# A change to a kernel

A Trainium2 kernel in raw Bass. Each change is traced through the code before it is run; then its result is given, and at the end why.

## The inputs

From the reference program:

~~~python
D_MODEL = 2048
BATCH = 1
SEQ = 512
DEPTH = 1
CTX_LEN = 256
GRID_W = 64
EPS = 1e-6
MIX_W = D_MODEL
HY_W = D_MODEL // 4
MLA_HEADS = 8
MLA_DN = 128
MLA_DR = 64
MLA_DV = 128
MLA_W = MLA_HEADS * MLA_DV
Q_RANK = D_MODEL // 4
KV_RANK = D_MODEL // 8
POOL_W = D_MODEL // 4
POOL_WINDOWS = (2, 4, 8, 16)
N_POOL_GROUPS = len(POOL_WINDOWS)
POOL_GROUP = POOL_W // N_POOL_GROUPS
SHORT_CONV = 3
FILTER_EMB = 33
FILTER_BANDS = (FILTER_EMB - 1) // 2
FILTER_HIDDEN = 64
DECAY_TARGET = 1e-2
FAST_DECAY = 0.3
SLOW_DECAY = 1.5
ROPE_BASE = 10000.0
Q_BLOCK = 128
ATTN_SCALE = (MLA_DN + MLA_DR) ** -0.5
OFF_HY = 0
OFF_HY_G = OFF_HY + 3 * HY_W
OFF_Q = OFF_HY_G + HY_W
OFF_KV = OFF_Q + Q_RANK
OFF_KR = OFF_KV + KV_RANK
OFF_MLA_G = OFF_KR + MLA_DR
OFF_POOL = OFF_MLA_G + MLA_W
OFF_POOL_G = OFF_POOL + POOL_W
N_IN = OFF_POOL_G + POOL_W
kernel_name = "hybrid_hyena_mla_pool_prefix_dit"
~~~

The reference program's inputs, by name, type and shape:

~~~text
x: float32 [1, 512, 2048]
c: float32 [1, 2048]
ctx: float32 [1, 256, 2048]
c_ctx: float32 [2048]
norm_g: float32 [1, 2048]
w_ada: float32 [1, 2048, 6144]
b_ada: float32 [1, 6144]
w_in: float32 [1, 2048, 4928]
hy_conv_w: float32 [1, 3, 1536]
hy_conv_b: float32 [1, 1536]
hf_w1: float32 [1, 33, 64]
hf_b1: float32 [1, 64]
hf_freq: float32 [1, 64]
hf_w2: float32 [1, 64, 64]
hf_b2: float32 [1, 64]
hf_w3: float32 [1, 64, 2048]
hy_bias: float32 [1, 2, 512]
q_norm_g: float32 [1, 512]
w_uq: float32 [1, 512, 1536]
kv_norm_g: float32 [1, 256]
w_ukv: float32 [1, 256, 2048]
w_pool: float32 [1, 4, 128, 128]
pool_scale: float32 [1, 512]
w_out: float32 [1, 2048, 2048]
final_norm_g: float32 [2048]
~~~

## The kernel

This version passes the check below. Parts that the changes do not touch are left out, as marked.

~~~python
import math
from contextlib import ExitStack
import numpy as np
import concourse.bass as bass
from concourse import mybir
F32 = mybir.dt.float32
F32R = mybir.dt.float32r
ALU = mybir.AluOpType
ACT = mybir.ActivationFunctionType
AX = mybir.AxisListType
P = 128
D = 2048
KT = D // P
L = 512
LC = 256
LK = L + LC
EPS = 1e-6
HEADS, DN, DR, DV = 8, 128, 64, 128
SCALE = (DN + DR) ** -0.5
HF = L // 2
P_BSH, P_BSC, P_NG = 0, 16, 32
P_CW, P_CB, P_HB, P_QG, P_KG, P_PS = 48, 84, 96, 104, 108, 110
N_PAR = 114
T_POOL, T_Q = 13, 17
U_KV = 21 * L
U_COLS = U_KV + 3 * LK
A_TILES = 5
B_GROUPS = 17
CH = 4
KW = 3
TF, TC = (4, 20), (9, 25)
NEIGHBOURS = (5, 6, 8, 8, 10, 10, 18, 19, 26, 26, 30, 34)
GATES = 39
# ... lines 34 to 39 stand in the diff
    return (k - EARLY) % KT
def block_at(p):
    return (p + EARLY) % KT
CHUNKS = [(1, 0, 0), (1, 1, 0), (1, 0, 1), (1, 1, 1)] + [(u, b, c) for u, b in (
    (7, 0), (6, 0), (4, 0), (2, 0), (2, 1), (7, 1), (6, 1), (4, 1), (5, 0), (5, 1), (3, 0), (3, 1)) for c in range(2)]
BANKS = {1: (0, 2), 2: (0, 2), 7: (4, 0), 4: (4, 0), 6: (6, 2), 5: (6, 2), 3: (6, 2)}
SIDES = (1, 7, 6, 4, 2, 5, 3)
PLACE = {1: 0, 7: 1, 6: 2, 4: 3, 2: 0, 5: 0, 3: 3}
ENDS = ((2, 0), (3, 0), (0, 0), (1, 0), (0, 1), (1, 1), (2, 1), (3, 1), (2, 2), (3, 2), (2, 3), (3, 3), (0, 2), (1, 2), (0, 3), (1, 3))
LAST_TOKENS = (2, 3, 0, 1)
def chunk_of(u, b, c):
    return CHUNKS.index((u, b, c))
def ended(tok, b):
    return ENDS.index((tok, b)) + 1
SUMS = (5, 7, 6, 4)
SUM_SLOTS, SUM_POOLS, SUM_STEPS = (8, 10, 12, 14, 16, 18, 24, 26, 28, 30, 32, 34, 36), (), (1, 2, 4, 5, 7, 8, 10, 11, 13, 14, 16, 17, 19, 20, 21, 22, 23, 25, 26)
N_RAW, N_HIGH = 4, 3
MAGIC = 1.5 * 2.0 ** 23
TWO_PI = (6.28125, 0.0019340515136719, 1.2556659e-06)
PI_MAX = 3.1415925
def backbone(nc, mem, t, out):
    U, UG, at = mem["U"], mem["UG"], mem["at"]
    ident, ones, eps = mem["ident"], mem["ones"], mem["eps"]
    with ExitStack() as ctx:
        def alloc(name, cols, dt=F32):
            return ctx.enter_context(nc.sbuf_tensor(name, [P, cols], dt))
        def sem(name):
            return ctx.enter_context(nc.semaphore(name))
        first_in, silu_c = alloc("first_in", 2 * KT + 131 + N_PAR + 2), alloc("silu_c", 2 * KT)
        cond, hf = first_in[:, 0:2 * KT], first_in[:, 2 * KT:2 * KT + 131]
        par, comb = first_in[:, 2 * KT + 131:2 * KT + 131 + N_PAR], first_in[:, 2 * KT + 131 + N_PAR:]
        mod, scale_bias = alloc("mod", 4 * KT), alloc("scale_bias", KT)
        nrm, small, shift_cols = alloc("nrm", 8), alloc("hy_small", 8), alloc("shift_cols", 8)
        psum = ctx.enter_context(nc.psum_tensor("pp", [P, 8, 512], F32))
        ps = [psum[:, i, :] for i in range(8)]
        AW = A_TILES * P
        FREE = 43.75
        h_hi, h_lo = at("h_hi", FREE, KT * L, F32R), at("h_lo", FREE + 16, KT * L, F32R)
        wb_hi = at("w_hi", FREE + 32, 2 * 1024, F32R)
        wb_raw, wb_lo = at("w_raw", FREE + 36, KW * 1024), at("w_lo", FREE + 36, KW * 1024, F32R)
        TAB, TMP = FREE + 42, FREE + 54
        c_in_place, tmp, rstd, rstd_c = at("c_raw", TAB, KT * LC), at("h_tmp", TAB + 8, 2 * LK), at("rstd", TAB + 11, L), at("rstd_c", TMP, LC)
# ... lines 82 to 88 stand in the diff
        wa_hi, wa_lo = at("wa_hi", 36.5, 2 * AW, F32R), at("wa_lo", 39, 2 * AW, F32R)
        fwd_hi, fwd_raw, fwd_lo = at("fwd_hi", TAB, 1536, F32R), at("fwd_raw", TAB + 4, 1536), at("fwd_lo", TAB + 4, 1536, F32R)
        inv_hi, inv_raw, inv_lo = at("inv_hi", TAB + 3, L, F32R), at("inv_raw", TAB + 7, L), at("inv_lo", TAB + 7, L, F32R)
        by_time = [at(f"y_by_time{x}", p, L) for x, p in enumerate((TAB + 8, TAB + 10))]
        last_hi, last_raw, last_lo = at("last_hi", 42.75, 256, F32R), at("last_raw", 43.25, 256), at("last_lo", 43.25, 256, F32R)
        T = at("temps", TMP, 5 * L)
        K = at("spectrum", 8, 8 * L)
        Z = at("z_spec", 24, 4 * L)
        h2 = at("filter_hidden", 28, L, F32R)
        steps_ = at("filter_steps", FREE, 4 * L)
        feats, arg, turns = steps_[0:33, 0:L], steps_[0:64, L:2 * L], steps_[0:64, 3 * L:4 * L]
        sines = (steps_[0:64, 2 * L:3 * L], at("filter_sine", 42.75, L)[0:64, :])
        tap_hi, tap_lo = at("tap_hi", 29, 4 * L, F32R), at("tap_lo", 33, 4 * L, F32R)
        g_hi, g_lo = at("g_hi", 29, 4 * L, F32R), at("g_lo", 33, 4 * L, F32R)
        w3_raw, w3_lo, w3_hi = at("w3_raw", 0, 2 * L), at("w3_lo", 0, 2 * L, F32R), at("w3_hi", 2, 2 * L, F32R)
        zt_hi, zt_lo = at("zt_hi", 0, 2 * L, F32R), at("zt_lo", 2, 2 * L, F32R)
        gate_raw, gate_acc = at("w_gate_raw", TAB, 4096), at("gate_acc", TAB + 8, 2048)
        gate_hi, gate_lo = at("gate_hi", TAB, 2048, F32R), at("gate_lo", TAB + 8, 2048, F32R)
        head_raw, wh_lo_, wh_hi_ = at("wh_raw", FREE, 2560), at("wh_lo", FREE + 5, 2560, F32R), at("wh_hi", FREE + 16, 2560, F32R)
        q_hi, q_lo = at("q_hi", FREE + 10, 2 * L, F32R), at("q_lo", FREE + 12, 2 * L, F32R)
        qr = at("q_rope", FREE + 14, 2 * L, F32R)
        k_hi, k_lo = at("k_hi", FREE + 21, 2 * LK, F32R), at("k_lo", FREE + 24, 2 * LK, F32R)
        v_hi, v_lo = at("v_hi", FREE + 27, 6 * 256, F32R), at("v_lo", FREE + 30, 6 * 256, F32R)
        pt_hi, pt_lo = at("pt_hi", FREE + 33, 6 * L, F32R), at("pt_lo", TAB + 10, 6 * L, F32R)
        qn_hi, qn_lo = at("qn_hi", TAB, 4 * L, F32R), at("qn_lo", 16 + T_Q, 4 * L, F32R)
        kv_hi, kv_lo = at("kv_hi", TAB + 4, 2 * LK, F32R), at("kv_lo", 37, 2 * LK, F32R)
        kr_hi, kr_lo = at("kr_hi", TAB + 7, LK, F32R), (at("kr_lo0", 40, LK, F32R), at("kr_lo1", TAB + 8.5, LK, F32R))
        wp, edge, st = at("w_pool", TMP + 4, 4 * P), at("edge", 24.75, 64), at("softmax_stats", 24.875, 16)
        side_places = ((33, 37), (TAB, TAB + 4), (FREE + 33, FREE + 37), (FREE + 25, FREE + 29))
        side_hi = [at(f"side_hi{i}", p[0], 2048, F32R) for i, p in enumerate(side_places)]
        side_lo = [at(f"side_lo{i}", p[1], 2048, F32R) for i, p in enumerate(side_places)]
        wo_places = (FREE, FREE + 5, FREE + 10, FREE + 21)
        wo_raw = [at(f"wo_raw{i}", p, 2048) for i, p in enumerate(wo_places)]
        wo_low_ = [at(f"wo_lo{i}", p, 2048, F32R) for i, p in enumerate(wo_places)]
        wo_high_ = [at("wo_hi0", 19, 2048, F32R), at("wo_hi1", FREE + 16, 2048, F32R), at("wo_hi2", 29, 2048, F32R)]
        w_sums = nc.dram_tensor("w_out_sums", [16, P, 2048], F32, kind="Internal").ap()
        gate_rows_, y_left = at("gate_rows", 25, D), at("y_left", TAB + 8, 8 * L)
        product1 = [[at(f"product1_{b}{t}", p, L) for t, p in enumerate(x)] for b, x in enumerate(((16, 17), (18, 23)))]
        product7 = [[at(f"product7_{b}{t}", p, L) for t, p in enumerate(x)] for b, x in enumerate(((FREE + 14, FREE + 15), (FREE + 41, 42.5)))]
        part6 = [at(f"part6_{t}", p, L) for t, p in enumerate((FREE + 9, FREE + 20))]
# ... lines 129 to 143 left out
        def w_sum(u, b, c):
            return w_sums[4 * SUMS.index(u) + 2 * b + c, :, :]
# ... lines 146 to 201 left out
        k_swapped, q_swapped = U[:, 9 * L:10 * L], at("q_swapped", FREE + 39, L)
# ... lines 203 to 207 left out
        pool_hi = [at(f"pool_hi{g}", p, L, F32R) for g, p in enumerate((FREE + 39, 42.5, FREE + 40, FREE + 41))]
        pool_lo = [at(f"pool_lo{g}", 16 + T_POOL + g, L, F32R) for g in range(4)]
        wp_hi, wp_lo = at("w_pool_hi", FREE + 4, 4 * P, F32R), at("w_pool_lo", TMP + 4, 4 * P, F32R)
# ... lines 211 to 236 left out
        root_done = sem("root_done")
        ada_mm, rows_done, comb_mm = sem("ada_mm"), sem("rows_done"), sem("comb_mm")
        mod_done, mod_scale, first_x_in, scaled = sem("mod_done"), sem("mod_scale"), sem("first_x_in"), sem("scaled")
# ... lines 240 to 262 left out
        nsq_done, nsum_done, sum_mm = sem("norm_sq_done"), sem("norm_sum_done"), sem("norm_sum_mm")
# ... lines 264 to 299 left out
        def _(eng):
# ... lines 301 to 311 left out
            def load_ada(b):
                if b >= 3:
                    eng.wait_ge(ada_mm, b - 2)
                dst, src = (ada[b % 3][:, 0:2048], t["w_scale"][b]) if b < EARLY else (ada[b % 3][:], t["w_ada"][b - EARLY])
                eng.dma_start(dst, src).then_inc(ada_in[b % 3], 16)
            def load_wa(j):
                if j >= 2:
                    eng.wait_ge(wa_lo_done, j - 1)
                if j >= EARLY + 2:
# ... lines 321 to 330 left out
            for j in range(2, KT):
# ... lines 332 to 335 left out
                if j in X_STEPS:
                    load_x(X_STEPS.index(j))
# ... lines 338 to 353 left out
            load_ada(LATE)
            eng.wait_ge(ada_mm, KT - 1)
# ... lines 356 to 428 left out
            def load_out(n):
# ... lines 430 to 432 left out
                if u in SUMS:
                    eng.wait_ge(sum_in[SUMS.index(u)], 128)
# ... lines 435 to 456 left out
            for i, tok in enumerate(LAST_TOKENS):
                left = y_left[:, 2 * tok * L:2 * (tok + 1) * L]
                rows = slice(tok * P, (tok + 1) * P)
                if i < 3:
                    for b in (2, 3):
                        eng.wait_ge(fin_done, 2 * i + b - 1)
                        eng.dma_start(out[rows, b * L:(b + 1) * L], y_block(tok, b)).then_inc(stored, 16)
                    eng.wait_ge(fin_act, 2 * i + 2)
                    eng.dma_start(out[rows, 0:1024], left).then_inc(stored, 16)
                else:
                    eng.wait_ge(fin_done, 7)
                    eng.dma_start(out[rows, 1024:1536], y_block(tok, 2)).then_inc(stored, 16)
                    eng.wait_ge(fin_act, 7)
                    eng.dma_start(out[rows, 0:L], left[:, 0:L]).then_inc(stored, 16)
                    eng.wait_ge(fin_done, 8)
                    eng.dma_start(out[rows, 1536:D], y_block(tok, 3)).then_inc(stored, 16)
            eng.wait_ge(stored, 208)
        @block.gpsimd
        def _(eng):
# ... lines 476 to 502 left out
            for o in range(2):
# ... lines 504 to 514 left out
                for i, slot in enumerate(SUM_SLOTS):
# ... lines 516 to 518 left out
            for i, x in enumerate((prob(0), q_square(0))):
                hi = sum_hi[:, 0:L if i else LK]
                eng.wait_ge(nsum_done, 3 * i + 1)
                if i:
                    eng.wait_ge(sum_mm, 5)
# ... lines 524 to 532 left out
            for g in range(4):
# ... lines 534 to 551 left out
                if g in SUM_POOLS:
                    sum_transfer(len(SUM_SLOTS) + SUM_POOLS.index(g))
            chunk_done(eng, 65)
            eng.wait_ge(sum_mm, 6)
            for g in (1, 2, 3, 0):
                if g == 0:
                    for i, n in enumerate(SUM_STEPS):
# ... lines 559 to 575 left out
            def gains(*blocks):
                for tok, b in blocks:
# ... lines 578 to 606 left out
        def _(eng):
            eng.dma_start(feats, t["feats"]).then_inc(feat_in, 16)
            eng.dma_start(mem["ident"][:], t["ident"]).then_inc(ident_in, 16)
            def first_tokens(j):
                s = j % 2
                x_there(eng, j)
                if j >= 2:
                    eng.wait_ge(mmA_done, j - 1)
                eng.wait_ge(mod_scale, j + 1)
                eng.activation(a_hi[:, s * L:(s + 1) * L], x_tile(j), ACT.Copy, scale=mod[:, 4 * j + 2:4 * j + 3]).then_inc(a_hi_done, 1)
                c_there(eng, j)
                eng.activation(lane(c_hi, s, LC, LC), c_tile(j), ACT.Copy, scale=mod[:, 4 * j + 3:4 * j + 4]).then_inc(a_hi_done, 1)
            def token_square(k):
                x_there(eng, k)
                if k >= 2:
                    eng.wait_ge(sum_done, k - 1)
                s = k % 2
                eng.activation(tmp[:, s * LK:s * LK + L], x_tile(k), ACT.Square).then_inc(sq_done, 1)
            def context_square(k):
                c_there(eng, k)
                if k >= 2:
                    eng.wait_ge(csum_done, k - 1)
                s = k % 2
                eng.activation(tmp[:, s * LK + L:(s + 1) * LK], c_tile(k), ACT.Square).then_inc(csq, 1)
            def token_root(r):
                eng.wait_ge(sum_mm, r + 1)
                eng.activation(tmp[:, r * LC:(r + 1) * LC], ps[7][:, 256:512], ACT.Sqrt, bias=eps[:, 0:1], scale=1.0 / D).then_inc(root_done, 1)
            def tokens(k):
                if k >= KT - EARLY:
                    eng.wait_ge(mmA_done, KT + 2)
                    eng.wait_ge(mod_done, shifts_of(block_at(k)))
                eng.wait_ge(scaled, k + 1)
# ... lines 639 to 659 stand in the diff
                    shift_of(k, 2 * k)
            def rows_of_w(j):
                eng.wait_ge(wa_in[j % 2], 16 * (j // 2) + 16)
                if j >= 2:
                    eng.wait_ge(mmA_done, j - 1)
                eng.activation(lane(wa_hi, j % 2, AW - DR, AW), wa_raw(j)[:, 0:AW - DR], ACT.Copy).then_inc(wa_hi_done, 1)
            eng.wait_ge(cond_in, 16)
            eng.activation(silu_c[:], cond, ACT.Silu).then_inc(silu_done, 1)
            eng.wait_ge(silu_done, 1)
            eng.wait_ge(const, 3)
            eng.activation(spread[:].rearrange("p (k r) -> p k r", r=32)[:, :, 0:2],
                           silu_c[:].rearrange("p (k r) -> p k r", r=2), ACT.Copy).then_inc(silu_done, 1)
            def sine(layer):
# ... lines 673 to 689 stand in the diff
                    eng.activation(nrm[:, 0:1], eps[:, 0:1], ACT.Sqrt)
                if j == 0:
                    token_square(0)
                    token_square(1)
                    context_square(0)
                if j + 1 < KT - 1:
                    context_square(j + 1)
                if j + 2 == KT - 1:
                    context_square(KT - 1)
                if j in (10, 11):
                    token_root(j - 10)
                if j + 1 in X_STEPS:
                    p = X_STEPS.index(j + 1)
                    token_square(2 * p)
                    token_square(2 * p + 1)
                if j >= 12:
                    tokens(2 * j - 24)
                    tokens(2 * j - 23)
                if j + 2 < KT:
                    rows_of_w(j + 2)
            def chunk_high(n):
                eng.wait_ge(wb_in[n % KW], 16 * (n // KW) + 16)
                if n >= 2:
                    chunk_done(eng, n - 2)
                eng.activation(lane(wb_hi, n % 2), lane(wb_raw, n % KW), ACT.Copy).then_inc(wb_hi_done, 1)
            def convolved(i, bank, signal, count):
                eng.activation(conv_raw(i), bank, ACT.Copy).then_inc(signal, 1)
                eng.wait_ge(signal, count)
                centre(i)
            def centre(i):
                eng.activation(conv_out(i), conv_raw(i), ACT.Identity, bias=par[:, P_CB + i:P_CB + i + 1],
                               scale=par[:, P_CW + 12 + i:P_CW + 13 + i]).then_inc(centre_done, 1)
            def shift_columns():
                eng.wait_ge(sum_mm, 4)
                eng.activation(shift_cols[:], ps[7][:, 256:264], ACT.Copy).then_inc(root_done, 1)
            def first_shifts():
                eng.wait_ge(root_done, 4)
                eng.wait_ge(evA_done, 5)
                for i in range(2):
                    eng.activation(conv_raw(i), conv_raw(i), ACT.Identity, bias=shift_cols[:, i:i + 1], scale=1.0).then_inc(shifted_in, 1)
# ... lines 730 to 737 left out
            def context_shift(i):
                eng.wait_ge(a_scaled, 3 + i)
                x = U[:, U_KV + i * LK:U_KV + (i + 1) * LK]
                eng.activation(x[:, 0:L], x[:, 0:L], ACT.Identity, bias=shift_cols[:, 2 + i:3 + i], scale=1.0)
                eng.activation(x[:, L:LK], x[:, L:LK], ACT.Identity, bias=shift_cols[:, 5 + i:6 + i], scale=1.0).then_inc(evA_done, 1)
# ... lines 743 to 771 left out
            def last_centre():
                eng.wait_ge(conv_done, 11)
                eng.wait_ge(ev_done, 14)
                eng.activation(conv_out(11), conv_raw(11), ACT.Identity, bias=par[:, P_CB + 11:P_CB + 12],
                               scale=par[:, P_CW + 23:P_CW + 24]).then_inc(centre_done, 1)
# ... lines 777 to 811 left out
            def biased(n):
                o = n // 2
                eng.wait_ge(tr_done, 2 * n + 2)
                for c in (2 * (n % 2), 2 * (n % 2) + 1):
                    eng.activation(u(c), u(c), ACT.Copy, scale=par[:, P_HB + 4 * o + c:P_HB + 4 * o + c + 1]).then_inc(bias_done, 1)
# ... lines 817 to 831 left out
            def context_root():
                eng.wait_ge(sum_mm, 5)
                eng.activation(prob(1)[:, 0:L], ps[4][:], ACT.Sqrt, bias=eps[:, 0:1], scale=1.0 / 256)
                eng.activation(prob(1)[:, L:LK], ps[5][:, 0:LC], ACT.Sqrt, bias=eps[:, 0:1], scale=1.0 / 256).then_inc(root_done, 1)
# ... lines 836 to 841 left out
            def query_root():
                eng.wait_ge(sum_mm, 6)
                eng.activation(tb, ps[4][:], ACT.Sqrt, bias=eps[:, 0:1], scale=1.0 / 512).then_inc(root_done, 1)
            def context_high():
                eng.wait_ge(comb_mm, KT + 2)
# ... lines 847 to 891 left out
            def exp(n):
# ... lines 893 to 896 left out
                eng.activation(prob(n % 3).rearrange("p (a b) -> p a b", a=2), psum[:, 2 * (n % 2):2 * (n % 2) + 2, 0:384], ACT.Exp,
                               bias=st[:, 4 * s + 1:4 * s + 2], scale=SCALE, accum_out=st[:, 4 * s + 2:4 * s + 3]).then_inc(e_done, 1)
# ... lines 899 to 906 left out
            def side_high(u, c):
                n = 2 * SIDES.index(u) + c
# ... lines 909 to 938 left out
            def hold(u, b):
                eng.wait_ge(wo_mm, chunk_of(u, b, 1) + 1)
                for i, x in enumerate((product1 if u == 1 else product7)[b]):
                    eng.activation(x[:], ps[BANKS[u][b] + i][:], ACT.Copy, scale=-1.0).then_inc(held, 1)
            def row_squares(tok, b):
                n = ended(tok, b)
                eng.wait_ge(res_done, n)
                if n > 1:
                    eng.wait_ge(osq_done, n - 1)
                eng.activation(out_tmp[:], y_block(tok, b), ACT.Square, accum_out=ss[:, 4 * tok + b:4 * tok + b + 1]).then_inc(osq_done, 1)
            def last_root(i):
                tok = LAST_TOKENS[i]
                eng.wait_ge(osq_done, ended(tok, 3))
                eng.wait_ge(row_sum, 1 + i)
                eng.activation(rs[:, 3 * tok + 1:3 * tok + 2], ss[:, 4 * tok + 3:4 * tok + 4], ACT.Sqrt, bias=rs[:, 3 * tok:3 * tok + 1],
                               scale=1.0 / D).then_inc(root_done, 1)
            def last_scale(i):
                tok = LAST_TOKENS[i]
                eng.wait_ge(row_scale, i + 1)
                eng.wait_ge(gained, 14 if i >= 2 else 12)
                for b in range(2):
                    eng.activation(y_block(tok, b), y_block(tok, b), ACT.Copy, scale=rs[:, 3 * tok + 2:3 * tok + 3]).then_inc(fin_act, 1)
            chunk_high(0)
            eng.wait_ge(sum_mm, 3)
            eng.activation(tmp[:, L:LK], ps[7][:, 0:256], ACT.Sqrt, bias=eps[:, 0:1], scale=1.0 / D).then_inc(root_done, 1)
            tokens(6)
            tokens(7)
            for i in range(2):
                eng.wait_ge(a_scaled, i + 1)
                eng.activation(conv_raw(i), ps[i][:], ACT.Copy).then_inc(evA_done, 1)
            for n in range(4 * B_GROUPS):
                if n and n % 4 == 0:
                    evacuate(2 * (n // 4) - 1)
                if n + 1 < 4 * B_GROUPS:
                    chunk_high(n + 1)
# ... lines 974 to 980 stand in the diff
                if n == 1:
                    tokens(12)
                    tokens(13)
                if n == 2:
                    late_shifts()
                    tokens(14)
                    tokens(15)
                    filter_weights(0)
                    for i in range(3):
                        context(i)
                if n == 12:
                    eng.wait_ge(tab_in, 48)
                    eng.activation(inv_hi[:], inv_raw[:], ACT.Copy).then_inc(fixed_hi, 1)
                if n == 3:
                    eng.wait_ge(tab_in, 32)
                    eng.activation(last_hi[:], last_raw[:], ACT.Copy)
                    eng.activation(fwd_hi[:], fwd_raw[:], ACT.Copy).then_inc(fixed_hi, 1)
                if n == 3:
                    shift_columns()
                if n in (TF[0] + 3, TF[1] + 3):
                    evacuate(2 * (n // 4))
                if n == TF[1] - 2:
                    filter_weights(1)
                if n == TC[1] + 6:
                    last_centre()
                if n == 41:
                    context_squares()
                if n == 45:
                    context_root()
# ... lines 1010 to 1025 left out
                for o in range(2):
# ... lines 1027 to 1031 left out
                    if f == 5:
                        eng.wait_ge(norm_mm, o + 1)
                        eng.activation(small[:, 0:4], ps[7][:, 0:4], ACT.Sqrt, bias=eps[:, 0:1], scale=0.5).then_inc(norm_root, 1)
# ... lines 1035 to 1049 left out
                for o in range(2):
                    if n - TC[o] in INVERSE:
                        inverse_by_time(2 * o + INVERSE.index(n - TC[o]))
# ... lines 1053 to 1166 left out
        def _(eng):
# ... lines 1168 to 1174 left out
            eng.memset(spread[:], 0.0).then_inc(const, 1)
            eng.wait_ge(cond_in, 16)
            eng.scalar_tensor_tensor(out=scale_bias[:], in0=par[:, P_BSC:P_BSC + KT], scalar=1.0, in1=par[:, P_NG:P_NG + KT],
                                     op0=ALU.add, op1=ALU.mult).then_inc(const, 1)
            def first_tokens(j):
                s = j % 2
                m = mod[:, 4 * j:4 * j + 4]
# ... lines 1182 to 1184 left out
            def first_context(j):
                s = j % 2
                m = mod[:, 4 * j:4 * j + 4]
# ... lines 1188 to 1190 left out
            def shifted(j):
                w, load = wa_raw(j), j + KT if j < EARLY else j
                eng.wait_ge(wa_in[j % 2], 16 * (load // 2) + 16)
                eng.wait_ge(mod_done, shifts_of(j))
                if j == EARLY:
                    eng.memset(shift_x[:, AW - DR:AW], 0.0)
                    eng.memset(shift_c[:, 3 * P - DR:3 * P], 0.0)
                for dst, x, sh in ((shift_x[:, 0:AW - DR], w[:, 0:AW - DR], mod[:, 4 * j:4 * j + 1]),
                                   (shift_c[:, 0:3 * P - DR], w[:, 2 * P:AW - DR], mod[:, 4 * j + 1:4 * j + 2])):
                    if j == EARLY:
# ... lines 1201 to 1221 left out
            def token_reciprocal(r):
                eng.wait_ge(root_done, r + 1)
                link(eng.reciprocal(rstd[:, r * LC:(r + 1) * LC], tmp[:, r * LC:(r + 1) * LC]))
            def scale(k):
# ... lines 1226 to 1228 left out
                eng.scalar_tensor_tensor(out=tmp[:, s * LK:s * LK + L], in0=x_tile(j), scalar=mod[:, 4 * j + 2:4 * j + 3],
                                         in1=rstd[:], op0=ALU.mult, op1=ALU.mult).then_inc(scaled, 1)
            def tokens(k):
# ... lines 1232 to 1234 left out
                eng.scalar_tensor_tensor(out=h_lo[:, bass.ts(k, L)], in0=tmp[:, s * LK:s * LK + L], scalar=mod[:, 4 * j:4 * j + 1],
# ... lines 1236 to 1239 left out
            def context_factor():
                eng.wait_ge(root_done, 3)
# ... lines 1242 to 1247 left out
            def hidden(layer):
                a = arg
                eng.wait_ge(mlp_mm, layer + 1)
                bias = hf[0:64, 128:129] if layer == 0 else hf[0:64, 130:131]
                eng.tensor_scalar(a, ps[6][0:64, :], bias, hf[0:64, 129:130], ALU.add, ALU.mult).then_inc(mlp_arg, 1)
# ... lines 1253 to 1265 left out
            for j in range(KT - 1):
# ... lines 1267 to 1270 left out
                if j + 1 >= EARLY:
# ... lines 1272 to 1280 left out
                if j + 1 in X_STEPS:
                    p = X_STEPS.index(j + 1)
# ... lines 1283 to 1289 left out
                if j >= 11:
                    scale(2 * j - 22)
                    scale(2 * j - 21)
# ... lines 1293 to 1305 left out
            def gate_rows_done():
                eng.wait_ge(comb_mm, KT + 2)
                eng.wait_ge(gate_in[0], 16 * 8 + 16)
                for i, b in enumerate((2, 6)):
# ... lines 1310 to 1312 left out
            def neighbour_taps(i):
                src, dst = conv_raw(i), conv_out(i)
                eng.wait_ge(centre_done, i + 1)
                link(eng.scalar_tensor_tensor(out=dst[:, 1:L], in0=src[:, 0:L - 1], scalar=par[:, P_CW + i:P_CW + i + 1],
                                              in1=dst[:, 1:L], op0=ALU.mult, op1=ALU.add))
                eng.scalar_tensor_tensor(out=dst[:, 0:L - 1], in0=src[:, 1:L], scalar=par[:, P_CW + 24 + i:P_CW + 25 + i],
# ... lines 1319 to 1437 left out
            def context_reciprocal(part):
                eng.wait_ge(root_done, 5)
                a, b = part * 256, part * 256 + 256
                link(eng.reciprocal(r_kv[:, a:b], prob(1)[:, a:b]))
            def context_norm(i):
                x = kv_t(i)
                eng.scalar_tensor_tensor(out=x, in0=x, scalar=par[:, P_KG + i:P_KG + i + 1], in1=r_kv,
# ... lines 1445 to 1462 left out
            def query_norm():
                for i in range(4):
                    x = q_t(i)
                    eng.scalar_tensor_tensor(out=x, in0=x, scalar=par[:, P_QG + i:P_QG + i + 1], in1=tb,
# ... lines 1467 to 1547 left out
            def pooled(g):
                eng.wait_ge(pool_mm, g + 1)
                x = UG[:, (12 + g) * L:(13 + g) * L]
                eng.scalar_tensor_tensor(out=x, in0=ps[7][:], scalar=par[:, P_PS + g:P_PS + g + 1], in1=x,
                                         op0=ALU.mult, op1=ALU.mult).then_inc(pool_out, 1)
            def side_low(u, c):
                n = 2 * SIDES.index(u) + c
# ... lines 1555 to 1602 left out
            def last_blocks(i):
                tok = LAST_TOKENS[i]
                r = rs[:, 3 * tok:3 * tok + 3]
                eng.wait_ge(root_done, i + 7)
# ... lines 1607 to 1609 left out
                mid, end = y_block(tok, 2), y_block(tok, 3)
                eng.tensor_scalar(mid, mid, r[:, 2:3], None, ALU.mult).then_inc(fin_done, 1)
                if i >= 2:
                    eng.scalar_tensor_tensor(out=as2(end), in0=as2(end), scalar=r[:, 2:3], in1=gain[:, 6:8, :], op0=ALU.mult, op1=ALU.mult).then_inc(fin_done, 1)
                else:
                    eng.tensor_scalar(end, end, r[:, 2:3], None, ALU.mult).then_inc(fin_done, 1)
# ... lines 1616 to 1620 left out
            scale(8)
            scale(9)
            for n in range(4 * B_GROUPS):
# ... lines 1624 to 1635 left out
                if n == 0:
                    tokens(8)
                    tokens(9)
                    scale(10)
                    scale(11)
                    tokens(10)
                    tokens(11)
                    scale(12)
                    scale(13)
                if n == 1:
                    tokens(12)
                    tokens(13)
                    scale(14)
                    scale(15)
                if n == 2:
                    tokens(14)
                    tokens(15)
                    for k in range(EARLY):
# ... lines 1654 to 1728 left out
                if n in (59, 60):
                    eng.wait_ge(root_done, 6)
# ... lines 1731 to 1846 left out
                if n == 20:
                    without_first(1)
                if n == 22:
                    block_out(2, 1)
                    block_out(3, 1)
                if n == 24:
                    block_out(2, 2)
                    block_out(3, 2)
                if n == 26:
                    block_out(2, 3)
                    block_out(3, 3)
                    row_mean(0)
                    row_mean(1)
                wo_low(n)
                if n in (16, 17):
                    side_low(5, n - 16)
                if n in (22, 23):
                    side_low(3, n - 22)
            for i in range(2):
                block_out(i, 2)
                last_blocks(i)
            row_mean(2)
            block_out(0, 3)
            last_blocks(2)
            row_mean(3)
            block_out(1, 3)
            last_blocks(3)
        @block.tensor
        def _(eng):
# ... lines 1876 to 1904 stand in the diff
                ch, cl = lane(c_hi, s, LC, LC), lane(c_lo, s, LC, LC)
                a, b = (lane(w, s, AW, AW)[:, i * P:(i + 1) * P] for w in (wa_hi, wa_lo))
                if i == 4:
                    xs, cs = ((a, hh), (a, hl)), ((a, ch), (a, cl))
                else:
                    xs = ((a, hh), (b, hh), (a, hl)) if first else ((a, hh), (a, hl), (b, hh))
                    cs = ((a, ch), (a, cl), (b, ch))
                for n, (w, x) in enumerate(xs):
                    if first and i == 0 and n:
                        eng.wait_ge(*((a_lo_done, 1) if n == 2 else (wa_lo_done, 1)))
                    mm = eng.matmul(ps[i][:], w, x, start=first and n == 0, stop=last and n == len(xs) - 1)
                if i >= 2:
                    if j == 0 and i == 2:
                        eng.wait_ge(a_lo_done, 2)
                    o = ps[5 + (i - 2) // 2][:, (i % 2) * LC:(i % 2 + 1) * LC]
                    for n, (w, x) in enumerate(cs):
                        mm = eng.matmul(o, w, x, start=first and n == 0 and i != 3, stop=last and n == len(cs) - 1, skip_group_check=True)
                return mm
            def square_sums(r):
                eng.wait_ge(sum_done, KT)
                eng.matmul(ps[7][:, 256:512], ones[:], rstd[:, r * LC:(r + 1) * LC], start=True, stop=True).then_inc(sum_mm, 1)
            def context_square_sums():
                eng.wait_ge(csum_done, KT)
                eng.wait_ge(root_done, 2)
                eng.matmul(ps[7][:, 0:256], ones[:], rstd_c[:], start=True, stop=True).then_inc(sum_mm, 1)
            def shift_columns():
                eng.wait_ge(row_sums, KT)
                for i in range(8):
                    w = shift_x[:, i * P:(i + 1) * P] if i < 5 else shift_c[:, (i - 5) * P:(i - 4) * P]
                    mm = eng.matmul(ps[7][:, 256 + i:257 + i], w, ones[:, 0:1], start=True, stop=True)
                mm.then_inc(sum_mm, 1)
            def hidden(layer):
                if layer == 0:
                    eng.wait_ge(cond_in, 16)
                    eng.wait_ge(feat_in, 16)
                    eng.matmul(ps[6][0:64, :], hf[0:33, 0:64], feats, start=True, stop=True).then_inc(mlp_mm, 1)
                else:
                    eng.wait_ge(mlp_sin, 1)
                    eng.matmul(ps[6][0:64, :], hf[0:64, 64:128], sines[0], start=True, stop=True).then_inc(mlp_mm, 1)
            eng.wait_ge(const, 1)
            at_work(4)
            hidden(0)
# ... lines 1947 to 1953 stand in the diff
                    eng.wait_ge(wa_lo_done, j + 1)
                    eng.wait_ge(a_lo_done, 2 * j + 1)
                else:
                    eng.wait_ge(wa_hi_done, 1)
                    eng.wait_ge(a_hi_done, 1)
                if j == 1:
                    eng.wait_ge(ident_in, 16)
                for i in range(A_TILES):
                    if i == 2 and j:
                        eng.wait_ge(a_lo_done, 2 * j + 2)
                    if j == 0 and i == 4:
# ... lines 1965 to 1979 stand in the diff
                        if i == 1:
                            context_square_sums()
                mm.then_inc(mmA_done, 1)
            def products(n, k, i):
                kk = (n % CH) * CH + k
                hh, hl = h_hi[:, kk * L:(kk + 1) * L], h_lo[:, kk * L:(kk + 1) * L]
                o, ol = (n % 2) * 1024 + k * 256 + i * P, (n % KW) * 1024 + k * 256 + i * P
                a, b = wb_hi[:, o:o + P], wb_lo[:, ol:ol + P]
                for m, (w, x) in enumerate(((a, hh), (a, hl), (b, hh))):
                    mm = eng.matmul(ps[i][:], w, x, start=(kk == 0 and m == 0), stop=(kk == KT - 1 and m == 2))
                return mm
            def half_chunk(n, part):
                c, g = n % CH, n // CH
                if part == 0:
                    eng.wait_ge(wb_lo_done, n + 1)
                    if g == 0:
                        eng.wait_ge(h_lo_done, 4 * c + 4)
                if c == 0:
                    if g:
                        eng.wait_ge(ev_done, 2 * g - 1 + part)
                    else:
                        eng.wait_ge(evA_done, 1 + part)
                if c in (0, 3):
                    for k in range(CH):
                        mm = products(n, k, part)
                    if c == 3:
                        mm.then_inc(tile_mm, 1)
                else:
                    for k in (2 * part, 2 * part + 1):
# ... lines 2009 to 2012 left out
            def passes(dst, ws, xs, first, last):
                for m, (w, x) in enumerate(((ws[0], xs[0]), (ws[0], xs[1]), (ws[1], xs[0]))):
                    mm = eng.matmul(dst, w, x, start=first and m == 0, stop=last and m == 2)
                return mm
            def taps(o, l):
# ... lines 2018 to 2024 left out
                else:
                    eng.wait_ge(evA_done, 5)
                    eng.wait_ge(root_done, 4)
# ... lines 2028 to 2055 left out
            def gate_sums():
                eng.wait_ge(gate_cut, 2)
                eng.wait_ge(y_done, 8)
                for c, b in enumerate((2, 3, 6, 7)):
                    for half in (gate_hi, gate_lo):
                        mm = eng.matmul(ps[b][:], ones[:].bitcast(F32R), half[:, c * L:(c + 1) * L], start=half is gate_hi, stop=half is gate_lo)
                mm.then_inc(comb_mm, 1)
# ... lines 2063 to 2125 left out
            for n in range(4 * B_GROUPS):
                half_chunk(n, 0)
                if n == 0:
                    ada_vectors(LATE)
                for o in range(2):
                    f = n - TF[o]
                    if 0 <= f < 4:
                        taps(o, f)
                    if 1 <= f < 5:
                        spectrum(o, f - 1)
                    if f == 4:
                        norms(o)
                    for half, c in ((0, n - TC[o]), (1, n - TC[o] - 4)):
                        m = 2 * o + half
                        if c == -2 * half:
                            transposes(m)
                        if c == (0 if half else 1):
                            forward(m)
                    if n - TC[o] == INVERSE[0]:
                        inverse(2 * o)
                    if n - TC[o] in UNTURNED:
                        unturned(2 * o + UNTURNED.index(n - TC[o]))
                if n == GATES + KT + 2:
                    gate_sums()
                if n == 44:
                    eng.wait_ge(nsum_done, 3)
                    for x in (sum_hi, sum_lo):
                        eng.matmul(ps[4][:], ones[:].bitcast(F32R), x[:, 0:L], start=x is sum_hi, stop=x is not sum_hi)
                        mm = eng.matmul(ps[5][:, 0:LC], ones[:].bitcast(F32R), x[:, L:LK], start=x is sum_hi, stop=x is not sum_hi)
                    mm.then_inc(sum_mm, 1)
                if n == 57:
                    eng.wait_ge(nsum_done, 6)
                    for x in (sum_hi, sum_lo):
                        mm = eng.matmul(ps[4][:], ones[:].bitcast(F32R), x[:, 0:L], start=x is sum_hi, stop=x is not sum_hi)
# ... lines 2160 to 2166 stand in the diff
                    if n - TC[o] == INVERSE[1]:
                        inverse(2 * o + 1)
            def both(hi, lo, a, n, rows=slice(None)):
                return hi[rows, a:a + n], lo[rows, a:a + n]
            eng.wait_ge(nrm_lo, 6)
            eng.wait_ge(kr_cut, 4)
            eng.wait_ge(gate_out, 1)
            def queries(h):
                eng.wait_ge(wh_lo, 3 * (h // 2) + 1)
                if h >= 2:
                    eng.wait_ge(k_lo_done, 2 * h if h % 2 else 2 * h + 1)
                for k in range(4):
                    mm = passes(query_bank(h)[:], both(wh_hi_, wh_lo_, k * 384 + (h % 2) * P, P), both(qn_hi, qn_lo, k * L, L), k == 0, k == 3)
                mm.then_inc(q_mm, 1)
            def keys(h, part):
                p = h // 2
                eng.wait_ge(wh_lo, 3 * p + 2)
                if part == 0 and h == 1:
                    eng.wait_ge(qr_copy, 1)
                elif part == 0 and h % 2:
                    eng.wait_ge(o_done, h - 2)
                elif part == 0 and h:
                    eng.wait_ge(v_lo_done, 3 * p)
                elif h:
                    eng.wait_ge(q_lo_done, h + 1)
                n = L if part == 0 else LC
                for k in range(2):
                    mm = passes(key_bank(h, part), both(wh_hi_, wh_lo_, WK[0] + k * 256 + (h % 2) * P, P),
                                both(kv_hi, kv_lo, k * LK + part * L, n), k == 0, k == 1)
# ... lines 2196 to 2264 left out
            def out_part(n, tok):
                u, b, c = CHUNKS[n]
                eng.wait_ge(wo_lo, n + 1)
                eng.wait_ge(mix_lo, 2 * SIDES.index(u) + c + 1)
                hi, lo, x_hi, x_lo = wo_high_[n % N_HIGH], wo_low_[n % N_RAW], side_hi[PLACE[u]], side_lo[PLACE[u]]
                for k in range(4):
                    x, w = (4 * c + k) * 256 + tok * P, k * L
                    for m, (a, v) in enumerate(((x_hi[:, x:x + P], hi), (x_hi[:, x:x + P], lo), (x_lo[:, x:x + P], hi))):
# ... lines 2273 to 2359 left out
        def at(name, tile, cols, dt=F32):
            return nc.alloc_sbuf_tensor_at(name, [P, cols], dt, offset=base + int(tile * 2048))
        mem["at"], mem["UG"], mem["U"] = at, alloc("UG", KT * L), alloc("U", U_COLS)
        backbone(nc, mem, t, out)
def layout(inputs):
# ... lines 2365 to 2368 left out
    par = np.concatenate([
# ... lines 2370 to 2381 left out
    rest = [np.roll(x, -EARLY * P, axis=0) for x in rest]
# ... lines 2383 to 2386 left out
    blocks = np.concatenate([ss[:, :, EARLY:], late], axis=2)
# ... lines 2388 to 2392 left out
    rows = [m[mirror if i % 2 else fours] for i, m in enumerate(waves)]
    tables = np.concatenate([m[i * P:(i + 1) * P, 0:256 if odd else P] for odd, m in zip((0, 1, 0, 1), rows) for i in range(2)]
# ... lines 2395 to 2416 left out
        at = np.concatenate([np.arange(8), np.arange(L - 8, L)])
# ... lines 2418 to 2425 left out
    return {
# ... lines 2427 to 2437 left out
        "first": np.concatenate([np.stack([cols(f["c"], KT), cols(f["c_ctx"], KT)], axis=2).reshape(P, 2 * KT), hf, par,
# ... lines 2439 to 2441 left out
        "w_scale": np.ascontiguousarray(ss[:, :, :EARLY, 1].transpose(2, 1, 0, 3)).reshape(EARLY, P, 2048),
        "w_ada": np.ascontiguousarray(blocks.transpose(2, 1, 0, 3, 4)).reshape(KT - EARLY + 1, P, 4096),
# ... lines 2444 to 2458 left out
~~~

## The check

Each version is built for the chip and then run in the instruction-level simulator with its race detector on. The run must end, and the outputs must be finite and agree with the reference within bounds. A version can fail by a data race, a semaphore race, a deadlock, NaN or inf, wrong values, a read of memory that it has not written, or a refusal by the build. The simulator fills memory that was never written with NaN and refuses most reads of bytes that still belong to an earlier tile.

## Change 1, to the kernel above

~~~diff
--- before.py
+++ after.py
@@ -34,6 +34,7 @@
 INVERSE, UNTURNED = (6, 9), (7, 10)
 X_STEPS = (0, 2, 4, 5, 7, 8, 9, 10)
 EARLY, LATE = 2, KT
+STRIPS = {-1: (0,), 0: (1,), 1: (2,), 2: (3, 4), 4: (5, 6), 6: (7, 8), 8: (9, 10), 10: (11, 12), 12: (13, 14), 14: (15,)}
 def shifts_of(k):
     return (KT - 1 + k if k < EARLY else k - 1)
 def place_of(k):
@@ -82,7 +83,7 @@
         a_hi, a_lo = at("a_hi", FREE + 14, 2 * L, F32R), at("a_lo", FREE + 30, 2 * L, F32R)
         spread = at("silu_spread", FREE + 13, 32 * KT)
         shift_x, shift_c = at("shift_x", TMP + 0.5, AW), at("shift_c", TMP + 1.75, 3 * P)
-        rows = at("mod_rows", TMP + 2.5, 256)
+        rows, late_rows = at("mod_rows", FREE + 25, 512), at("late_rows", TMP + 2.5, 256)
         ada = [at(f"ada_raw{s}", p, 4096) for s, p in enumerate((16, 24, FREE + 32))]
         wa_raw_ = at("wa_raw", 32, 2 * AW)
         c_hi, c_lo = at("hc_hi", 34.5, 2 * LC, F32R), at("hc_lo", 35.5, 2 * LC, F32R)
@@ -639,21 +640,25 @@
                 s, j = k % 2, block_at(k)
                 eng.activation(h_hi[:, bass.ts(k, L)], tmp[:, s * LK:s * LK + L], ACT.Identity,
                                bias=mod[:, 4 * j:4 * j + 1], scale=1.0).then_inc(h_hi_done, 1)
-            def rows_out(b):
-                eng.wait_ge(ada_mm, b + 1)
-                a = P if b < EARLY else 0
-                eng.activation(rows[:, a:256], ps[7][:, a:256], ACT.Copy).then_inc(rows_done, 1)
+            def rows_out(j):
+                blocks = STRIPS[j]
+                eng.wait_ge(ada_mm, blocks[-1] + 1)
+                a = P if blocks[0] < EARLY else 0
+                eng.activation(rows[:, a:256 * len(blocks)], ps[7][:, a:256 * len(blocks)], ACT.Copy).then_inc(rows_done, 1)
+            def late_rows_out():
+                eng.wait_ge(ada_mm, LATE + 1)
+                eng.activation(late_rows[:], ps[7][:, 0:256], ACT.Copy).then_inc(rows_done, 1)
             def shift_of(k, at_column):
                 eng.activation(mod[:, 4 * k:4 * k + 2], ps[7][:, at_column:at_column + 2], ACT.Identity,
                                bias=par[:, P_BSH + k:P_BSH + k + 1], scale=1.0).then_inc(mod_done, 1)
-            def modulation(j):
-                eng.wait_ge(comb_mm, j + 1)
-                if j in (11, 12):
-                    eng.wait_ge(sum_mm, j - 10)
-                eng.activation(mod[:, 4 * j + 2:4 * j + 4], ps[7][:, 2:4], ACT.Identity, bias=scale_bias[:, j:j + 1],
-                               scale=par[:, P_NG + j:P_NG + j + 1]).then_inc(mod_scale, 1)
-                if j >= EARLY:
-                    shift_of(j, 0)
+            def modulation(k, at_column):
+                eng.wait_ge(comb_mm, k + 1)
+                if k in (11, 12):
+                    eng.wait_ge(sum_mm, 1)
+                eng.activation(mod[:, 4 * k + 2:4 * k + 4], ps[7][:, at_column + 2:at_column + 4], ACT.Identity, bias=scale_bias[:, k:k + 1],
+                               scale=par[:, P_NG + k:P_NG + k + 1]).then_inc(mod_scale, 1)
+                if k >= EARLY:
+                    shift_of(k, at_column)
             def late_shifts():
                 eng.wait_ge(comb_mm, LATE + 1)
                 for k in range(EARLY):
@@ -673,17 +678,19 @@
                 eng.wait_ge(mlp_arg, 2 * layer + 2)
                 eng.activation(sines[layer], arg, ACT.Sin).then_inc(mlp_sin, 1)
             eng.activation(nrm[:, 0:1], eps[:, 0:1], ACT.Sin)
-            rows_out(0)
+            rows_out(-1)
             rows_of_w(0)
             eng.wait_ge(const, 4)
-            modulation(0)
+            modulation(0, 0)
             first_tokens(0)
             sine(0)
             for j in range(KT - 1):
-                rows_out(j + 1)
+                if j in STRIPS:
+                    rows_out(j)
                 if j == 0:
                     rows_of_w(1)
-                modulation(j + 1)
+                for i, k in enumerate(STRIPS.get(j, ())):
+                    modulation(k, 4 * i)
                 first_tokens(j + 1)
                 if j == 1:
                     sine(1)
@@ -974,7 +981,7 @@
                 if n == 0:
                     tokens(8)
                     tokens(9)
-                    rows_out(LATE)
+                    late_rows_out()
                     hidden_high()
                     tokens(10)
                     tokens(11)
@@ -1876,29 +1883,35 @@
             def at_work(n):
                 for _ in range(n):
                     eng.matmul(ps[5][:, 0:P], ones[:], ones[:], start=True, stop=True)
-            def ada_vectors(b):
-                if b:
+            def ada_vectors(b, at_column=0):
+                if b and at_column == 0:
                     eng.wait_ge(mod_scale, b)
-                if b > EARLY:
+                if b > EARLY and at_column == 0:
                     eng.wait_ge(mod_done, b - EARLY)
                 if b == LATE:
                     eng.wait_ge(root_done, 3)
                 eng.wait_ge(ada_in[b % 3], 16 * (b // 3) + 16)
-                n = P if b < EARLY else 256
+                n, end = P if b < EARLY else 256, at_column + 256
                 for kk in range(KT):
                     if b == 0 and kk == 8:
                         at_work(1)
                         eng.wait_ge(hf_in, 16)
                     strip = kk % 4
-                    mm = eng.matmul(ps[7][32 * strip:32 * strip + 32, 256 - n:256], spread[:, 32 * kk:32 * kk + 32],
+                    mm = eng.matmul(ps[7][32 * strip:32 * strip + 32, end - n:end], spread[:, 32 * kk:32 * kk + 32],
                                     ada[b % 3][:, kk * n:(kk + 1) * n], start=kk < 4, stop=kk >= KT - 4,
                                     tile_position=(0, 32 * strip))
                 mm.then_inc(ada_mm, 1)
-            def combine(b):
-                eng.wait_ge(rows_done, b + 1)
+            def combined(x, a, b, column):
                 if b >= EARLY:
-                    eng.matmul(ps[7][:, 0:2], rows[:, 0:P], comb[:], start=True, stop=True)
-                eng.matmul(ps[7][:, 2:4], rows[:, P:2 * P], comb[:], start=True, stop=True).then_inc(comb_mm, 1)
+                    eng.matmul(ps[7][:, column:column + 2], x[:, a:a + P], comb[:], start=True, stop=True)
+                eng.matmul(ps[7][:, column + 2:column + 4], x[:, a + P:a + 2 * P], comb[:], start=True, stop=True).then_inc(comb_mm, 1)
+            def combine(j):
+                eng.wait_ge(rows_done, sorted(STRIPS).index(j) + 1)
+                for i, b in enumerate(STRIPS[j]):
+                    combined(rows, 256 * i, b, 4 * i)
+            def combine_late():
+                eng.wait_ge(rows_done, len(STRIPS) + 1)
+                combined(late_rows, 0, LATE, 0)
             def tile(i, j):
                 first, last, s = j == 0, j == KT - 1, j % 2
                 hh, hl = a_hi[:, s * L:(s + 1) * L], a_lo[:, s * L:(s + 1) * L]
@@ -1947,7 +1960,7 @@
             eng.wait_ge(silu_done, 2)
             ada_vectors(0)
             at_work(1)
-            combine(0)
+            combine(-1)
             at_work(3)
             for j in range(KT):
                 if j:
@@ -1965,15 +1978,19 @@
                         eng.wait_ge(mlp_arg, 3)
                     mm = tile(i, j)
                     if j == 0 and i == 1:
-                        combine(1)
+                        combine(0)
                         hidden(1)
-                    if i == 0 and j + 1 < KT:
-                        if j in (11, 12):
-                            eng.wait_ge(root_done, j - 10)
-                        ada_vectors(j + 1)
-                    if i == 1 and 0 < j < KT - 1:
-                        combine(j + 1)
+                    if i == 0:
+                        if j == 12:
+                            eng.wait_ge(root_done, 2)
+                        for x, b in enumerate(STRIPS.get(j, ())):
+                            ada_vectors(b, 256 * x)
+                    if i == 1 and j and j in STRIPS:
+                        combine(j)
                     if i == 1 and j in (10, 11):
+                        if j == 11:
+                            eng.wait_ge(mod_done, 11)
+                            eng.wait_ge(root_done, 1)
                         square_sums(j - 10)
                     if j == KT - 1 and i < 2:
                         mm.then_inc(mmA_done, 1)
@@ -2160,7 +2177,7 @@
                     mm.then_inc(sum_mm, 1)
                 half_chunk(n, 1)
                 if n == 1:
-                    combine(LATE)
+                    combine_late()
                 if n == 3:
                     shift_columns()
                 for o in range(2):
~~~

### Trace

1. Hunks in order.
 - `STRIPS`: groups ada blocks 0 to 15 under steps -1 to 14, five of them pairs besides (11, 12).
 - `rows` moves to `FREE + 25`, 512 columns; `late_rows` takes `TMP + 2.5`, 256 columns.
 - ACT `rows_out`, `late_rows_out`, `modulation(k, at_column)`: `ps[7]`, `mod`, `ada_mm`, `rows_done`, `comb_mm`, `sum_mm`, `mod_scale`, `mod_done`.
 - ACT loop: one `rows_out` per strip, then up to two modulations.
 - ACT n == 0: `late_rows_out()`.
 - PE `ada_vectors(b, at_column)`, `combined`, `combine`, `combine_late`: bank 7, columns 0:512.
 - PE call sites: start `combine(-1)`, j == 0 `combine(0)`, the tile loop, the waits at j == 11 and 12, n == 1.

2. Coverage. The strips list 0, 1, 2, 3-4, 5-6, 7-8, 9-10, 11-12, 13-14, 15, each once and in order. `first_tokens(j + 1)` needs block j + 1: at j = 2 block 3 is made; at j = 3 there is no strip, but block 4 was made at j = 2; at j = 13 block 14 came at j = 12; at j = 14 block 15 is made. Closed.

3. `rows_done` values. `sorted(STRIPS)` is -1, 0, 1, 2, 4, 6, 8, 10, 12, 14. `index(j) + 1` gives 1 for -1, 5 for j = 4 and 10 for j = 14. `late_rows_out` makes 11, and `len(STRIPS) + 1` is 11. Each ACT increment matches one PE wait. Closed.

4. `ada_mm`. Each block still increments once. `rows_out(2)` waits `ada_mm` 5, after blocks 3 and 4. `rows_out(-1)` copies 128:256, which `end - n:end` with n = 128 wrote. For a pair `rows[:, 0:512]` copies 0:512, all written. Closed, with no unwritten read.

5. Bits of bank 7. Block 3 accumulates in 0:256 and ends at kk = 15 with `stop`; block 4 then starts in 256:512 with `start=kk < 4` per quadrant. The Trainium skill (PSUM) says a first matmul clears the bits of the whole bank in its quadrant, not the data. Block 3's group is finished by then, so its data stays. `combined` also starts and stops in single matmuls. Closed.

6. Can `ada_vectors(3)` overwrite columns that ACT still reads? It waits `mod_scale` 3 and `mod_done` 1: blocks 0 to 2 scaled, block 2 shifted. Block 4 at column 256 skips the waits, but sits behind block 3 on PE, so its issue is after them. At j = 4, b = 5 waits `mod_scale` 5 and `mod_done` 3 (blocks 2, 3, 4). Closed.

7. Reuse of `rows`. `rows_out(4)` overwrites what `combine(2)` read. It waits `ada_mm` 7, which comes later on PE; the Trainium skill (TensorE) says matmuls complete in program order. Closed.

8. Placement of `rows`. It covers FREE+25 to FREE+26, inside `h_lo` (FREE+16 to +32), which is slot k = 9. `a_lo` starts at FREE+30, `a_hi` ends at FREE+16, `ada[2]` starts at FREE+32. DVE's `tokens(9)` runs at n == 0, after the whole first phase; the last reader of `rows` is `combine(14)`, which feeds `modulation(15)`. The lines that place the x tiles are left out, so these cannot be checked further. `late_rows` is TMP+2.5 to +3.0, after `shift_c`, which ends at TMP+2.5. No printed overlap.

9. Square sums. At j = 10 PE does `combine(10)` for 11 and 12, then `square_sums(0)` on `ps[7][:, 256:512]`. `modulation(11)` and `(12)` wait `sum_mm` 1, so all three writes are finished before ACT reads bank 7. At j = 11 PE waits `mod_done` 11 (block 12's shift is the eleventh) and `root_done` 1 before `square_sums(1)`. Does it hang? `token_root(0)` stands in ACT's loop at j = 10 behind `first_tokens(11)`, which needs `mmA_done` 10, tiles 0 to 9. PE has passed those. At j = 12 `root_done` 2 comes from ACT's loop j = 11, behind `first_tokens(12)`, which needs `mmA_done` 11. PE has passed it. No cycle. Both sets of waits keep ACT's reads of columns 0:8 away from PE's writes of 256:512, disjoint columns of one bank.

10. Loads. Does block 4's vector at PE j = 2 need an ada load that sync has not issued? `load_ada(4)` waits `ada_mm` 2, met at j = 0. The order of the calls in sync's loop is left out; with three buffers block 4 only needs block 1 finished. `load_wa` waits on `wa_lo_done` up to j - 1. No printed cycle.

11. The two modulations of a pair. PE in `combine(2)` runs, after `rows_done` 5 is not needed but 4 is (index 3 plus 1):
 `combined(rows, 0, 3, 0)`: writes 0:2, then 2:4, and increments `comb_mm` to 4.
 `combined(rows, 256, 4, 4)`: writes 4:6, then 6:8, and increments to 5.
 ACT runs `modulation(3, 0)`: `eng.wait_ge(comb_mm, k + 1)` is 4, then it reads `ps[7][:, 2:4]`, then `shift_of(3, 0)` reads 0:2.
 Does anything hold ACT until block 4's matmuls are finished, or PE until ACT has read? ACT waits only 4. PE has no wait between the two `combined` calls. So PE writes `ps[7][:, 4:8]` on all four quadrants while ACT may read `ps[7][:, 0:4]` on the same quadrants.

12. Does the disjointness of columns save it? The Trainium skill (PSUM) says a TensorE write and a ScalarE read in one bank and quadrant at once raise a collision even at disjoint columns, with wrong data in the reader, and that PSUM is to be guarded by bank. ACT is typically already parked on `comb_mm` because `rows_out(2)` just preceded it, so it starts as the second pair of matmuls runs. No ordering edge exists on any schedule.

13. In the version before, one block per `combine` meant its last matmul made the increment, and the next PE write to bank 7 waited on `mod_scale`, or ACT waited on `sum_mm`. The pair removes that ordering. The same hole is at j = 4, 6, 8 and 12 (blocks 5-6, 7-8, 9-10, 13-14). Only 11-12 is covered, by `sum_mm` 1. Single strips are unaffected.

14. Late part. `combine_late` waits 11 and writes 0:4; `late_shifts` waits `comb_mm` 17. `shift_columns` at n == 3 waits `row_sums`, whose producer `shifted` waits `mod_done` for the shifts. Closed.

15. Weighing. Counts, values, buffers and progress hold on the printed lines. The one open place is bank 7 within a pair, first met at j = 2: `modulation(3, 0)` against `combined(rows, 256, 4, 4)`. The columns are disjoint, so a detector that compares only bytes would let it pass and the values would be right. One that follows the bank rule reports it. The forecast is a data race by PSUM bank conflict.

Verdict before the run: it fails with a data race (chance of passing: 27 in 100).

### Result

The version failed with a data race.

~~~text
PsumBankConflict: PSUM bank conflict (core 0): Activation READ(pp) and the earlier PE WRITE(pp) both use PSUM bank 7, partitions 0-31, and nothing orders them: the earlier instruction is PE instruction #149 and engine Activation is only synchronized with PE instructions through #147.
Prior Instruction I-4442 :  PE Matmult out=[dt.float32@pp_set+3590:[[4096, 128], [1, 2]]] in=[dt.float32@first_in_set+277:[[279, 128], [1, 2]], dt.float32@mod_rows_63_set+384:[[512, 128], [1, 128]]] start_tensor_calc=True stop_tensor_calc=True tile_size=(128, 128) tile_position=(0, 0)  update:S[comb_mm]++1
Current Instruction I-1074 : ACT Activation wait:S[comb_mm]>=4 out=[dt.float32@mod_set+14:[[64, 128], [1, 2]]] in=[dt.float32@pp_set+3586:[[4096, 128], [1, 2]], dt.float32@scale_bias_set+3:[[16, 128], [1, 1]], dt.float32@first_in_set+198:[[279, 128], [1, 1]], 0] func=ActivationFunctionType.Identity  update:S[mod_scale]++1
~~~

## Trying a fix

Step 11 of the trace found this fault. I-4442 writes pp+3590, bank 7 columns 6:8, for block 4; I-1074, waiting comb_mm>=4, reads pp+3586, columns 2:4, for block 3. The repair must hold each modulation until its strip's last combine, covering every pair.

~~~diff
--- before.py
+++ after.py
@@ -653,5 +653,5 @@
                                bias=par[:, P_BSH + k:P_BSH + k + 1], scale=1.0).then_inc(mod_done, 1)
             def modulation(k, at_column):
-                eng.wait_ge(comb_mm, k + 1)
+                eng.wait_ge(comb_mm, next(s[-1] for s in STRIPS.values() if k in s) + 1)
                 if k in (11, 12):
                     eng.wait_ge(sum_mm, 1)
~~~

For block 3 the wait becomes comb_mm 5, the increment of PE's last write in the pair. `combine` waits only before its first matmul, so no cycle arises. The next vectors already wait for mod_scale and mod_done of both blocks, and the square sums have their own waits. The remaining risk lies in left-out lines: the order of loads and x tiles that may overlap the moved `rows`. That risk is moderate, since the run stopped early. Chance of passing: 80 in 100.

The patched version passed the check.

The run confirms that the wait for the strip's last block removes the reported conflict, and that no second fault shows in the simulator; the patched version was not run on a chip. The patch cures the fault at all the pairs and leaves `STRIPS` whole. It gives up the overlap of a pair's first modulation with the second block's combine. For blocks 11 and 12 the `sum_mm` wait already gave this order. The printed lines show no other place to mend.

## Why change 1 failed

The deciding rule is per bank and quadrant, not per column. The Trainium skill (PSUM) states it, and the message applies it by naming bank and partitions. Before the change, each `combine` made one block and raised `comb_mm` on its last matmul, so the count stood for all of that `combine`'s writes; with a pair, the first block's count leaves the second block's matmuls unordered against ACT's reads.

On a chip it would do harm: the skill page gives `PSUM_COLLISION` for a TensorE write against a ScalarE read in one bank and quadrant, disjoint columns included, with mostly wrong data for the reader. A chip was not run.

The trace in hindsight. The forecast was right; steps 11 and 12 decided it. The result settles step 15's doubt whether the detector compares only bytes: it checks banks. Step 13's same hole at j = 4, 6, 8 and 12 follows from the code but was not reported by the run; the patched version closes it too, since every modulation of a pair waits for the pair's last block. Steps 8 and 10 left placement and the order of sync's calls to omitted lines, and step 14 rested on an omitted line for who increments `row_sums`; the patched version shows no fault there in the simulator.

To carry over. When a change batches several matmul results into one PSUM bank and signals each one separately, check that every write of the batch to that bank and quadrant is ordered against each read of it by another engine, even where the columns are disjoint: either the reader waits for the last write, or the next write waits until the read is done.
